# A change to a kernel

A Trainium2 kernel in raw Bass for eight cores. Each change is traced through the code before it is run; then its result is given, and at the end why.

## The inputs

From the reference program:

~~~python
D_MODEL = 1024
BATCH = 1
SEQ = 16384
DEPTH = 1
CHUNK = 64
D_A = D_MODEL
D_B = D_MODEL
GROUP = 64
CONV_A_WIDTH = 31
CONV_B_WIDTH = 3
D_FF = 4 * D_MODEL
N_ADA = 6
D_IN = 2 * D_A + 3 * D_B + 2 * D_MODEL
LN_EPS = 1e-5
DEEPNORM_ALPHA = (2.0 * DEPTH) ** 0.25
DEEPNORM_BETA = (8.0 * DEPTH) ** -0.25
kernel_name = "hybrid_conformer_shortconv_gated_block"
def setup_inputs(seed: int = 0) -> dict:
    key = jax.random.key(seed)
    ks = jax.random.split(key, 24)
    f32 = jnp.float32
    L, D = DEPTH, D_MODEL
    def nrm(k, shape, scale):
        return jax.random.normal(k, shape, f32) * scale
    return {
        "x": nrm(ks[0], (BATCH, SEQ, D), 1.0),
        "c": nrm(ks[1], (BATCH, D), 1.0),
        "w_ada": nrm(ks[2], (L, D, N_ADA * D), 0.2 * D ** -0.5),
        "b_ada": nrm(ks[3], (L, N_ADA * D), 0.02),
        "w_in": nrm(ks[4], (L, D, D_IN), D ** -0.5),
        "b_in": nrm(ks[5], (L, D_IN), 0.02),
        "conv_a_w": nrm(ks[6], (L, CONV_A_WIDTH, D_A), CONV_A_WIDTH ** -0.5),
        "conv_a_b": nrm(ks[7], (L, D_A), 0.02),
        "ln_a_g": 1.0 + nrm(ks[8], (L, D_A), 0.02),
        "ln_a_b": nrm(ks[9], (L, D_A), 0.02),
        "w_a_out": nrm(ks[10], (L, D_A, D), D_A ** -0.5),
        "b_a_out": nrm(ks[11], (L, D), 0.02),
        "conv_b_w": nrm(ks[12], (L, CONV_B_WIDTH, D_B), CONV_B_WIDTH ** -0.5),
        "w_b_out": nrm(ks[13], (L, D_B, D), D_B ** -0.5),
        "w_o": nrm(ks[14], (L, D, D), DEEPNORM_BETA * D ** -0.5),
        "b_o": nrm(ks[15], (L, D), 0.02),
        "ln1_g": 1.0 + nrm(ks[16], (L, D), 0.02),
        "ln1_b": nrm(ks[17], (L, D), 0.02),
        "w_up": nrm(ks[18], (L, D, D_FF), D ** -0.5),
        "b_up": nrm(ks[19], (L, D_FF), 0.02),
        "w_down": nrm(ks[20], (L, D_FF, D), DEEPNORM_BETA * D_FF ** -0.5),
        "b_down": nrm(ks[21], (L, D), 0.02),
        "ln2_g": 1.0 + nrm(ks[22], (L, D), 0.02),
        "ln2_b": nrm(ks[23], (L, D), 0.02),
    }
~~~

## The kernel

This version passes the check below. Parts that the changes do not touch are left out, as marked.

~~~python
import numpy as np
import concourse.bass as bass
import concourse.mybir as mybir
from concourse.bass_utils import run_bass_kernel_spmd
F32 = mybir.dt.float32
BF16 = mybir.dt.bfloat16
AF = mybir.ActivationFunctionType
ALU = mybir.AluOpType
NCORES = 8
D = 1024
KC = 8
SEQ = 16384
TPC = SEQ // NCORES
NB = 2
TB = TPC // NB
NS = TB // 512
NT = TB // 128
HALO = 32
R = 8
NPH = TB // R
HC = HALO // R
PW = NPH + HC
TW = R * PW
# ... lines 24 to 29 stand in the diff
LN_AT = [11, 8]
NORM_AT = [{**{("x", 12 + i): [i] for i in range(12)}, **{("g", i): [12 + i] for i in range(4)}},
           {**{("x", 9 + i): [2 * i, 2 * i + 1] for i in range(7)}, ("g", 0): [14], ("g", 1): [15]}]
SILU_AT = [{**{("x", 14 + i): [i] for i in range(10)}, **{("g", i): [10 + i] for i in range(6)}},
           {**{("x", 10 + i): [2 * i, 2 * i + 1] for i in range(6)}, **{("g", i): [12 + i] for i in range(4)}}]
DFF = 4096
FC = DFF // 128
ALPHA = float(2.0 ** 0.25)
# ... lines 38 to 48 left out
    def step(self, key, by=1):
        self.n += by
        self.book[self.name, key] = self.n
        return self.h, by
    def at(self, key):
        return self.h, (1 if self.told is None else self.told[self.name, key])
class Line:
# ... lines 56 to 58 left out
    def wait_ge(self, sem, val):
        k = str(sem)
        if self.past.get(k, 0) < val:
            self.eng.wait_ge(sem, val)
            self.past[k] = val
def build_program(told=None):
    nc = bass.Bass("TRN2", target_bir_lowering=False)
    pe, act, dve, pool, sp = nc.tensor, nc.scalar, nc.vector, nc.gpsimd, nc.sync
    P, A, V, G, S = Line(pe), Line(act), Line(dve), Line(pool), Line(sp)
    book = {}
    def sem(name):
        return Sem(nc, name, book, told)
    def din(name, shape):
        return nc.dram_tensor(name, shape, F32, kind="ExternalInput").ap()
    xs = din("xs", [TPC + HALO, D])
# ... lines 74 to 76 left out
    bg_d = din("bg", [128, 2048])
    bc_d = din("bc", [128, 6144])
    w_ada = din("w_ada", [D, 6 * D])
    w_in = din("w_in", [D, 7 * D])
    w_a_out = din("w_a_out", [D, D])
    w_b_out = din("w_b_out", [D, D])
    w_o = din("w_o", [D, D])
    w_up = din("w_up", [D, DFF])
    w_down = din("w_down", [DFF, D])
    y = nc.dram_tensor("y", [TPC, D], F32, kind="ExternalOutput").ap()
    x1d = nc.dram_tensor("x1d", [TPC, D], F32, kind="Internal").ap()
# ... lines 88 to 91 left out
    HSZ = TW * KC * 2
    OFF_H = [A0, A0 + HSZ]
# ... lines 94 to 96 left out
    OFF_CB = A0 + 5 * HSZ
    OFF_WT = OFF_CB + 32768
    OFF_TMP = OFF_WT + 10240
    OFF_TQ = OFF_TMP + 16384
# ... lines 101 to 103 left out
    def sb(off, shape, dtype, name):
        made[0] += 1
        return nc.alloc_sbuf_tensor_at("%s_%d" % (name, made[0]), list(shape), dtype, offset=lo + off).ap()
# ... lines 107 to 115 left out
    bob = sb(o, [128, D], BF16, "bob"); o += 2048
    bdb = sb(o, [128, D], BF16, "bdb"); o += 2048
    g1b = sb(o, [128, D], F32, "g1b"); o += 4096
    g2b = sb(o, [128, D], F32, "g2b"); o += 4096
# ... lines 120 to 136 left out
    sums = sb(OFF_TQ + 2304, [128, 2, 128], F32, "sums")
    ssum = sb(OFF_TQ + 3328, [128, NPH], F32, "ssum")
    halo = [sb(OFF_TQ + 1280 + i * 512, [128, KC, R, HC], BF16, "halo") for i in range(2)]
    bank = [nc.alloc_psum_tensor("bank%d" % i, [128, 512], F32).ap() for i in range(8)]
    wb = [sb(W0 + i * 8192, [128, 8, 512], BF16, "wb") for i in range(NWB)]
    wlast = [sb(o_, [128, 8, 512], BF16, "wlast") for o_ in (OFF_WT, OFF_TMP + 4096)]
    identf = sb(OFF_TMP, [128, 128], F32, "identf")
    cst_f = sb(OFF_TMP + 1024, [128, 160], F32, "cstf")
# ... lines 145 to 152 stand in the diff
          [sb(OFF_CB + i * 4096, [128, D], F32, "xt") for i in range(6)]]
    xn = [[sb(OFF_WT + i * 2048, [128, D], BF16, "xn") for i in range(5)],
          [sb(OFF_CB + 24576 + i * 2048, [128, D], BF16, "xn") for i in range(3)]]
    u = [sb(OFF_U, [128, KC, TW], BF16, "u") for b in range(NB)]
    ur = [sb(OFF_UR, [128, 4, R, 2, PW], BF16, "ur") for b in range(NB)]
    sg = [sb(OFF_TMP + i * 2048, [128, 512], F32, "sg") for i in range(3)]
    cbuf = [sb(OFF_CB, [128, 4, 2 * R, NPH], F32, "cbuf") for b in range(NB)]
    wt2 = [sb(OFF_WT + i * 5120, [128, 4, LAGS, 128], BF16, "wt") for i in range(2)]
    cbf = [sb(OFF_TMP + 6144 + i * 1024, [128, 512], BF16, "cbf") for i in range(4)]
    csq = [sb(OFF_TMP + 10240 + i * 1024, [128, 512], BF16, "csq") for i in range(4)]
    mean = sb(OFF_TMP + 14336, [128, NPH], F32, "mean")
    rstd = sb(OFF_TMP + 14848, [128, NPH], F32, "rstd")
    msq = sb(OFF_TMP + 15360, [128, NPH], F32, "msq")
    u2 = [sb(OFF_UR, [128, KC, TB], BF16, "u2") for b in range(NB)]
    nb = [sb(o_, [128, 2 * R, NPH], BF16, "nb") for o_ in [OFF_TMP + 6144, OFF_TMP + 10240, OFF_WT, OFF_WT + 4096]]
    p = [sb(off, [128, KC, TW], BF16, "p") for off in (OFF_P, OFF_H[0])]
# ... lines 169 to 175 stand in the diff
    NX = [4, 5]
    h2n = [[sb(o_, [128, D], BF16, "h2n") for o_ in [OFF_WT + 8192, OFF_CACT]],
           [sb(o_, [128, D], BF16, "h2n") for o_ in [OFF_TMP + 12288, OFF_TMP + 14336]]]
    h2T = [sb(OFF_H[b], [128, KC, TB], BF16, "h2T") for b in range(NB)]
    fT = sb(OFF_P, [128, FC, TB], BF16, "fT")
    rr = [sb(o_, [128, 512], BF16, "rr") for o_ in [OFF_WT + 8192, OFF_WT + 9216, OFF_TAB, OFF_TAB + 1024]]
    x1r = [sb(o_, [128, D], F32, "x1r") for o_ in [OFF_H[0] + i * 4096 for i in range(4)] + [OFF_CB + 16384 + i * 4096 for i in range(4)]]
    gt = [sb(OFF_TMP + i * 2048, [128, 512], F32, "gt") for i in range(2)]
# ... lines 184 to 192 left out
        return xs[HALO + b * TB:HALO + (b + 1) * TB].rearrange("(n r) d -> r n d", r=R)[t]
    def halfcols(b, kc, s):
        return phases(hT[b][:, kc, :])[:, 4 * s:4 * s + 4, HC:PW]
    def pcols(b, t, j, c):
        r0, r1 = CH[b][c]
        return t[:, j, r0 * PW:r1 * PW] if b == 0 else phases(t[:, j, :])[:, r0:r1, HC:PW]
    def pview(b, ap, c):
        r0, r1 = CH[b][c]
# ... lines 201 to 209 stand in the diff
    d_ur = [[sem("d_ur%d_%d" % (jb, c)) for c in range(3)] for jb in range(4)]
    d_u2 = [sem("d_u2_%d" % jb) for jb in range(4)]
    d_wo = [sem("d_wo%d" % h) for h in range(2)]
    d_wl = [sem("d_wl%d" % i) for i in range(2)]
    d_xr = [sem("d_xr%d" % i) for i in range(5)]
    d_x1s = [sem("d_x1s%d" % i) for i in range(5)]
    d_x1r = [sem("d_x1r%d" % t) for t in range(NT)]
    d_y = [sem("d_y%d" % t) for t in range(NT)]
    d_yh = [sem("d_yh%d" % h) for h in range(2)]
    p_tr, p_ada, p_gate, p_val = sem("p_tr"), sem("p_ada"), sem("p_gate"), sem("p_val")
    p_cv, p_st, p_gb, p_cb = sem("p_cv"), sem("p_st"), sem("p_gb"), sem("p_cb")
    p_mg, p_mv, p_pj, p_up, p_dn, p_dw = sem("p_mg"), sem("p_mv"), sem("p_pj"), sem("p_up"), sem("p_dn"), sem("p_dw")
    a_c, a_sd, a_h, a_mo, a_sg, a_cq, a_rs, a_nb, a_hn, a_rr = (sem(n) for n in (
        "a_c", "a_sd", "a_h", "a_mo", "a_sg", "a_cq", "a_rs", "a_nb", "a_hn", "a_rr"))
    v_k, v_bs, v_st, v_rc, v_xn, v_h, v_mod, v_mo, v_pr, v_hl, v_wt, v_cb, v_ln, v_nm, v_dg = (sem(n) for n in (
        "v_k", "v_bs", "v_st", "v_rc", "v_xn", "v_h", "v_mod", "v_mo", "v_pr", "v_hl", "v_wt", "v_cb", "v_ln", "v_nm", "v_dg"))
    v_sg, v_v, v_tb, v_mg, v_x1, v_af, v_l1, v_f, v_gt, v_xr, v_y, v_g, v_wo = (sem(n) for n in (
        "v_sg", "v_v", "v_tb", "v_mg", "v_x1", "v_af", "v_l1", "v_f", "v_gt", "v_xr", "v_y", "v_g", "v_wo"))
    g_id, g_bias, g_x, g_xb = sem("g_id"), sem("g_bias"), sem("g_x"), sem("g_xb")
    WG, WX, WGB, WM, WU, WD = [0, 18], [4, 22], [8, 26], [10, 28], [36, 50], [44, 58]
    def wev(i, part=0):
        whole = not (i < 2 or 10 <= i < 18 or 28 <= i < 36)
        return (d_wa if whole or part == 0 else d_wb)[i % NWB].at(i)
# ... lines 233 to 247 left out
    def pe_program():
        def trans(key, src, n, ready, prev):
# ... lines 250 to 258 left out
            i.then_inc(*p_tr.step(key))
# ... lines 260 to 263 left out
        def cols(nts, one):
# ... lines 265 to 267 left out
            for i_, nt in enumerate(nts):
                P.wait_ge(*d_ada[nt if nt < 4 else 4 + nt % 2].at(nt))
                for j in range(4):
                    c_ = i_ * 4 + j
                    for kc in range(KC):
                        i = pe.matmul(bank[bi][:, c_:c_ + 1], wada[nt][:, kc, j * 128:(j + 1) * 128], cact[:, kc:kc + 1],
                                      start=(kc == 0), stop=(kc == KC - 1))
            i.then_inc(*p_ada.step(nts))
        def gate(nt):
            bi, was = take(("ada", nt), (v_g, nt))
# ... lines 278 to 284 stand in the diff
        def pair(kind, b, j, c, wa, wv):
            jj = j % 4
            key = (kind, b, j, c)
            P.wait_ge(*wev(wa, jj // 2))
            for e in hT_ready(b, CH[b][c][1]):
                P.wait_ge(*e)
            bi, was = take(key + ("g",), (a_sg, key))
            if was:
# ... lines 293 to 301 left out
        def stats(b, m):
# ... lines 303 to 306 left out
            for k, src in enumerate((cbf[2 * m % 4], csq[2 * m % 4], cbf[(2 * m + 1) % 4], csq[(2 * m + 1) % 4])):
                i = pe.matmul(bank[6][32 * k:32 * k + 32, :], smask, src, start=(m == 0), stop=(m == 7))
            i.then_inc(*p_st.step((b, m)))
        def spread(b):
            P.wait_ge(*v_ln.at((b, "sum")))
            P.wait_ge(*d_sums.at(0))
# ... lines 313 to 328 left out
        def gb(b, j, s, wg):
# ... lines 330 to 345 left out
            for n_, (k3, o0, o1, r0, dn) in enumerate(seq):
# ... lines 347 to 349 left out
        def branch(b, br, g, idx, w):
# ... lines 351 to 355 left out
            mm8(grp4(bank[bi]), lambda kc: wb[w % NWB][:, kc, jj * 128:(jj + 1) * 128], lambda kc: halfcols(b, kc, s), p_mg.step(key))
# ... lines 357 to 360 left out
            for kc in range(KC):
                if br == 0:
                    P.wait_ge(*v_v.at((b, kc, s)))
                else:
                    P.wait_ge(*d_u2[kc // 2].at(b))
# ... lines 366 to 371 left out
                P.wait_ge(*was[0].at(was[1]))
                P.wait_ge(*v_wo.at((h, 3)))
                P.wait_ge(*v_mg.at((b, 7, t // 4)))
                mm8(bank[bi], lambda kc: mg[b][:, kc, t * 128:(t + 1) * 128], lambda kc: wo[h][:, kc, :], p_pj.step((b, t, h)))
        def glu(b):
            n = 0
            for g in range(2):
                wa, wv = WG[b] + 2 * g, WG[b] + 2 * g + 1
# ... lines 380 to 388 stand in the diff
            n = 0
            for g in range(2):
                wx, wc = WX[b] + 2 * g, WX[b] + 2 * g + 1
                for jj in range(4):
                    for c in range(len(CH[b])):
                        pair("p", b, 4 * g + jj, c, wx, wc)
                        for q in CONV_AT[b].get(n, ()):
                            conv(b, q)
                            if q > 2 and q % 2 == 1:
                                stats(b, (q - 3) // 2)
# ... lines 399 to 407 stand in the diff
        def gbs(b):
            for g in range(2):
                for jj in range(4):
# ... lines 411 to 419 stand in the diff
            for g in range(4):
                wB, wA = WM[b] + 2 * g, WM[b] + 2 * g + 1
                for br, idx in ((0, 0), (0, 1), (1, 0), (0, 2), (1, 1), (0, 3), (1, 2), (1, 3)):
                    branch(b, br, g, idx, wB if br == 0 else wA)
                    for t in range(NT):
                        gq, i_ = divmod(t, 3)
                        if b == 0 and n == 9 * gq + 8 + 2 * i_:
# ... lines 427 to 438 left out
        def up(b):
            n = 0
            for g in range(8):
                w = WU[b] + g
                for jj in range(4):
                    for s in range(NS):
# ... lines 445 to 458 left out
        def down(b):
# ... lines 460 to 469 left out
            for gq in range(4):
                w = WD[b] + gq
                for t in range(NT):
                    if gq == 0:
                        if t < 6:
                            P.wait_ge(*held[t][0].at(held[t][1]))
                        elif b == 0:
# ... lines 477 to 483 left out
                    elif t == NT - 1:
# ... lines 485 to 510 left out
    def gb_by_act(j, s):
        return s == 0 or j * NS + s >= 6
# ... lines 513 to 515 left out
    for b_ in range(NB):
        for g_ in range(2):
            for c_ in range(len(CH[b_])):
                for jj_ in range(4):
                    sg_seq["u", b_, 4 * g_ + jj_, c_] = 0
# ... lines 521 to 523 left out
        for j_ in range(8):
            for s_ in range(NS):
                sg_seq["gb", b_, j_, s_] = 0
        for g_ in range(4):
            for br_, idx_ in ((0, 0), (0, 1), (1, 0), (0, 2), (1, 1), (0, 3), (1, 2), (1, 3)):
                sg_seq["m", b_, br_, g_, idx_] = 0
    sg_at = [*sg_seq]
    sg_seq = {k: i for i, k in enumerate(sg_at)}
# ... lines 532 to 541 left out
    def act_program():
        def root(sl, n, eps, key):
            A.wait_ge(*v_st.at(key))
            act.activation(sl[2][:n, :], sl[1][:n, 1:2], AF.Sqrt, bias=eps[:n, :], scale=1.0).then_inc(*a_sd.step(key))
        def evac0(i):
            key = ("h", 0, i)
            A.wait_ge(*p_tr.at(key))
# ... lines 549 to 557 left out
        def evac(kind, b, t, nd):
            key = (kind, b, t)
            sc, sh = (SC1, SH1) if kind == "h" else (SC2, SH2)
            A.wait_ge(*p_tr.at(key))
            A.wait_ge(*v_mod.at((2, 3, 0, 1) if kind == "h" else (8, 9)))
# ... lines 563 to 567 left out
        def modulate(c):
            r0, r1 = CH[0][c]
            A.wait_ge(*v_mod.at((2, 3, 0, 1)))
            A.wait_ge(*v_h.at(("h", 0, r1)))
            A.wait_ge(*a_h.at(("h", 0, r1)))
# ... lines 573 to 576 left out
        def gate(key, src, n, func, col, done):
            A.wait_ge(*done)
            if sg_free(key):
                A.wait_ge(*sg_free(key))
            act.activation(sg_of(key)[:, 0:n], src[:, 0:n], func, bias=pvec[:, PV_BIN + col:PV_BIN + col + 1], scale=1.0).then_inc(*a_sg.step(key))
        def pair(kind, b, j, c):
            key = (kind, b, j, c)
            gate(key, bank[bank_of[key + ("g",)]], pwidth(b, c), AF.Sigmoid if kind == "u" else AF.Identity,
                 (8 if kind == "u" else 32) + j, p_gate.at(key))
        def squares(b, q):
# ... lines 587 to 594 stand in the diff
                A.wait_ge(*v_mg.at((0, 7, 1)))
            A.wait_ge(*v_cb.at((b, q)))
            src = cbuf[b][:, q // 4, (q % 4) * 4:(q % 4) * 4 + 4, :]
            act.activation(grp4(cbf[t]), src, AF.Identity)
            act.activation(grp4(csq[t]), src, AF.Square).then_inc(*a_cq.step((b, q)))
        def silus(b, k):
            jb, hh, part = k // 4, (k // 2) % 2, k % 2
            A.wait_ge(*v_nm.at((b, 2 * jb + hh, 1)))
            if k == 0:
                A.wait_ge(*p_cv.at((b, 15)))
# ... lines 605 to 610 left out
        def norm(b, t):
            k = t % NX[b]
            sl = slB[t % 4]
            A.wait_ge(*v_rc.at(("x0", b, t, "nm")))
            if t > 1:
                A.wait_ge(*p_tr.at(("h2", b, t - 2)))
            elif b == 0 and t == 0:
                A.wait_ge(*d_u2[3].at(1))
                A.wait_ge(*d_u2[2].at(1))
# ... lines 620 to 631 left out
        def xc(b):
            n = 0
            for j in range(8):
                for c in range(len(CH[b])):
# ... lines 636 to 638 left out
                    if n == LN_AT[b]:
                        A.wait_ge(*v_ln.at((b, "var")))
# ... lines 641 to 644 left out
        def gbs(b):
            for j in range(8):
                for s in range(NS):
                    key = ("gb", b, j, s)
                    if gb_by_act(j, s):
                        gate(key, bank[bank_of[key]], 512, AF.Identity, 16 + j, p_gb.at(key))
                    n = j * NS + s
                    for k in SILU_AT[b].get(("g", n), ()):
                        silus(b, k)
        def merge(b):
            n = 0
            for g in range(4):
                for br, idx in ((0, 0), (0, 1), (1, 0), (0, 2), (1, 1), (0, 3), (1, 2), (1, 3)):
                    key = (b, br, g, idx)
                    j = 2 * g + idx // 2
                    gate(("m",) + key, bank[bank_of[("mg",) + key]], 512, AF.Sigmoid, (48 if br == 0 else 40) + j, p_mg.at(key))
# ... lines 661 to 678 left out
        def up(b):
            for n in range(64):
                fc = n // 2
                A.wait_ge(*p_up.at((b, n)))
                if n > 3:
                    A.wait_ge(*v_f.at((b, n - 4)))
                elif b == 0 and n == 0:
                    A.wait_ge(*p_tr.at(("h2", 0, 7)))
                    A.wait_ge(*d_x1s[3].at((0, 7)))
                    A.wait_ge(*a_hn.at((0, 7)))
# ... lines 689 to 693 left out
        A.wait_ge(*d_pvec.at(0))
        act.activation(cact, pvec[:, PV_C:PV_C + 8], AF.Silu).then_inc(*a_c.step(0))
        A.wait_ge(*v_k.at("eps2"))
# ... lines 697 to 711 left out
    def dve_program():
# ... lines 713 to 721 left out
        def recip(sl, n, key, nm=False):
# ... lines 723 to 725 left out
            if nm:
                dve.tensor_scalar(sl[3][:n, :], sl[1][:n, 0:1], sl[2][:n, 0:1], -1.0, ALU.mult, ALU.mult).then_inc(*v_rc.step(key + ("nm",)))
        def xnorm(b, i):
# ... lines 729 to 731 left out
            if i >= m:
                V.wait_ge(*p_tr.at(("h", b, i - m)))
            elif b == 1:
                V.wait_ge(*a_nb.at((0, 15)))
            dve.tensor_scalar(xn[b][i % m][:n, :], xt[b][k][:n, :], sl[1][:n, 0:1], sl[2][:n, 0:1],
                              ALU.subtract, ALU.mult).then_inc(*v_xn.step((b, i)))
# ... lines 738 to 741 left out
        def evac0(i):
            key = ("h", 0, i)
            V.wait_ge(*p_tr.at(key))
# ... lines 745 to 753 left out
        def evac(kind, b, t, nd):
            key = (kind, b, t)
            sc, sh = (SC1, SH1) if kind == "h" else (SC2, SH2)
            V.wait_ge(*p_tr.at(key))
            psb = bank[7].bitcast(BF16).rearrange("p (k t) -> p k t", k=8)
            for kc in range(KC - nd, KC):
                out = hT[1][:, kc, t * PW + HC:(t + 1) * PW] if kind == "h" else h2T[b][:, kc, t * 128:(t + 1) * 128]
                i = dve.tensor_scalar(out, psb[:, kc, :], modT[:, sc + kc:sc + kc + 1], modT[:, sh + kc:sh + kc + 1], ALU.mult, ALU.add)
            i.then_inc(*v_h.step(key))
        def mod(nts, c_, dst, one):
            V.wait_ge(*p_ada.at(nts))
            return dve.scalar_tensor_tensor(modT[:, dst:dst + 8], bank[bank_of["cols", nts]][:, c_:c_ + 8], 1.0 if one else 0.0,
                                            pvec[:, PV_BADA + dst:PV_BADA + dst + 8], ALU.add, ALU.add)
        def gate(nt, gb):
            half = nt % 2
            V.wait_ge(*p_ada.at(nt))
            gh = gb[:, half * 512:(half + 1) * 512]
            dve.scalar_tensor_tensor(gh, bank[bank_of["ada", nt]], 1.0 / ALPHA, gh, ALU.mult, ALU.add).then_inc(*v_g.step(nt))
        def gate_bias(i, gb):
            V.wait_ge(*d_bg[i].at(0))
            dve.tensor_scalar(gb, gb, 1.0, 1.0 / ALPHA, ALU.add, ALU.mult).then_inc(*v_g.step(("bias", i)))
            V.wait_ge(v_g.h, v_g.n)
        def modulate(c):
# ... lines 777 to 779 left out
            for kc in range(5):
                view = hT[0][:, kc, r0 * PW:r1 * PW]
                i = dve.tensor_scalar(view, view, modT[:, SC1 + kc:SC1 + kc + 1], modT[:, SH1 + kc:SH1 + kc + 1], ALU.mult, ALU.add)
            i.then_inc(*v_mo.step(c))
        def pair(kind, b, j, c):
            key = (kind, b, j, c)
            dst = u[b] if kind == "u" else p[b]
# ... lines 787 to 789 left out
            dve.scalar_tensor_tensor(pcols(b, dst, j, c), pview(b, bank[bank_of[key + ("v",)]], c), pvec[:, col:col + 1],
                                     pview(b, sg_of(key), c), ALU.add, ALU.mult).then_inc(*v_pr.step(key + ("s",)))
            if b == 0:
                c0, c1 = CH[0][c][0] * PW, CH[0][c][1] * PW
                hv = phases(dst[:, j, c0:c1])[:, :, 0:HC]
                V.wait_ge(v_pr.h, v_pr.n)
                dve.tensor_scalar(hv, hv, mask_col, None, ALU.mult).then_inc(*v_pr.step(key + ("m",)))
# ... lines 797 to 802 left out
        def build_wt(b, q):
# ... lines 804 to 807 left out
            dve.tensor_tensor(wt2[q % 2].rearrange("p a m (c q) -> p (a m) c q", q=R), tab, msk, ALU.mult).then_inc(*v_wt.step((b, q)))
        def conv(b, q):
            V.wait_ge(*p_cv.at((b, q)))
            dve.tensor_tensor(cbuf[b][:, q // 4, (q % 4) * 4:(q % 4) * 4 + 4, :], grp4(bank[bank_of["cv", b, q]]),
                              pvec[:, PV_CAB + q * 4:PV_CAB + q * 4 + 4].unsqueeze(2).broadcast_to([128, 4, NPH]), ALU.add).then_inc(*v_cb.step((b, q)))
            if q + 2 < 16:
                build_wt(b, q + 2)
        def ln_sums(b):
            V.wait_ge(*p_st.at((b, 7)))
# ... lines 817 to 824 stand in the diff
            V.wait_ge(v_ln.h, v_ln.n)
            dve.scalar_tensor_tensor(rstd, bank[7][:, NPH:2 * NPH], 1.0 / D, msq, ALU.mult, ALU.subtract).then_inc(*v_ln.step((b, "var")))
        def norm_sub(b, i):
            jb, hh, part = i // 4, (i // 2) % 2, i % 2
            v_ = cbuf[b][:, jb, hh * 8:(hh + 1) * 8, :]
            if part:
                V.wait_ge(v_nm.h, v_nm.n)
            dve.tensor_tensor(v_, v_, (rstd if part else mean).unsqueeze(1).broadcast_to([128, 8, NPH]),
                              ALU.mult if part else ALU.subtract).then_inc(*v_nm.step((b, 2 * jb + hh, part)))
        def build_dg3(b, j):
            dve.tensor_tensor(dg3[j % 2], ident.unsqueeze(1).broadcast_to([128, 3, 128]),
                              pvec[:, PV_CBW + j * 3:PV_CBW + j * 3 + 3].unsqueeze(2).broadcast_to([128, 3, 128]), ALU.mult).then_inc(*v_dg.step((b, j)))
        def glu(b):
            if b == 1:
                V.wait_ge(*p_mv.at((0, 0, 3, 3)))
                put_halo(0, u[1])
            n = 0
            for g in range(2):
                for c in range(len(CH[b])):
                    for jj in range(4):
                        pair("u", b, 4 * g + jj, c)
                        if b == 0 and n == 0:
# ... lines 847 to 857 stand in the diff
        def xc(b):
            if b == 0:
                V.wait_ge(*d_wtab.at(0))
                V.wait_ge(*p_tr.at(("h", 0, 8)))
# ... lines 862 to 867 stand in the diff
                for c in range(len(CH[b])):
                    pair("p", b, j, c)
                    for q in CONV_AT[b].get(n, ()):
                        conv(b, q)
                    if n == LN_AT[b]:
                        ln_sums(b)
                        ln_var(b)
                    if n == LN_AT[b] + 1:
                        V.wait_ge(*a_rs.at(b))
                        dve.reciprocal(rstd, rstd).then_inc(*v_ln.step((b, "rstd")))
                        V.wait_ge(v_ln.h, v_ln.n)
                        build_dg3(b, 0)
# ... lines 880 to 888 stand in the diff
                keep_halo(1, p[0])
        def gbs(b):
            for j in range(8):
                for s in range(NS):
                    key = ("gb", b, j, s)
                    n = j * NS + s
                    if not gb_by_act(j, s):
                        V.wait_ge(*p_gb.at(key))
                        col = PV_BIN + 16 + j
                        dve.tensor_scalar(sg_of(key), bank[bank_of[key]], pvec[:, col:col + 1], None, ALU.add).then_inc(*v_sg.step(key))
                        V.wait_ge(v_sg.h, v_sg.n)
                    else:
                        V.wait_ge(*a_sg.at(key))
                    V.wait_ge(*p_cb.at((b, j, s)))
                    dve.tensor_tensor(v[b][:, j, s * 512:(s + 1) * 512], bank[bank_of["cb", b, j, s]], sg_of(key), ALU.mult).then_inc(*v_v.step((b, j, s)))
                    if s == NS - 1 and j + 2 < 8:
# ... lines 905 to 913 stand in the diff
            V.wait_ge(*d_wo[h].at(0))
            part = wo[h][:, 2 * k:2 * k + 2, :]
            dve.tensor_tensor(part, part, g1b[:, h * 512:(h + 1) * 512].unsqueeze(1).broadcast_to([128, 2, 512]), ALU.mult).then_inc(*v_wo.step((h, k)))
        def merge(b):
            n = 0
            for g in range(4):
                for br, idx in ((0, 0), (0, 1), (1, 0), (0, 2), (1, 1), (0, 3), (1, 2), (1, 3)):
# ... lines 921 to 925 left out
                    V.wait_ge(*d_u2[0].at(b))
                    V.wait_ge(*d_u2[1].at(b))
                    if v_mg.n:
                        V.wait_ge(v_mg.h, v_mg.n)
                    if br == 0:
                        dve.tensor_tensor(tb[s], src, sg_of(("m",) + key), ALU.mult).then_inc(*v_tb.step(key))
                    else:
                        dve.scalar_tensor_tensor(tb[2], src, pvec[:, PV_BAO + j:PV_BAO + j + 1], sg_of(("m",) + key),
                                                 ALU.add, ALU.mult).then_inc(*v_tb.step(key))
# ... lines 935 to 947 left out
        def affine(dst, sl, gcol, bcol):
            dve.scalar_tensor_tensor(dst, dst, sl[1][:, 0:1], gcol, ALU.subtract, ALU.mult).then_inc(*v_af.step(v_af.n))
            V.wait_ge(v_af.h, v_af.n)
            return dve.scalar_tensor_tensor(dst, dst, sl[2][:, 0:1], bcol, ALU.mult, ALU.add)
        def p3(b, t, lag, lags):
# ... lines 953 to 961 left out
            if lag == lags[1]:
                recip(slA[t % 4], 128, ("x1", b, t))
                V.wait_ge(*d_bc.at(0))
# ... lines 965 to 971 left out
        def up(b):
            for n in range(64):
# ... lines 974 to 977 left out
                dve.tensor_tensor(fT[:, fc, s * 512:(s + 1) * 512], rr[n % 4], rr[n % 4], ALU.mult).then_inc(*v_f.step((b, n)))
# ... lines 979 to 981 left out
        def down(b):
            def resid(h, t):
                hs = slice(h * 512, (h + 1) * 512)
                V.wait_ge(*p_dn.at((b, h, t)))
                if b == 0 and h == 0 and t == 0:
                    V.wait_ge(*p_tr.at(("h2", 1, 7)))
                    V.wait_ge(*d_x1s[2].at((1, 7)))
                dve.tensor_tensor(gt[t % 2], bank[t], g2b[:, hs], ALU.mult).then_inc(*v_gt.step((b, h, t)))
# ... lines 990 to 997 left out
            def out(t):
                recip(sl5[t], 128, ("y", b, t))
                V.wait_ge(*d_bc.at(1))
# ... lines 1001 to 1026 left out
        V.wait_ge(*d_cst.at(0))
        dve.tensor_copy(cmask, cst_f).then_inc(*v_k.step("cmask"))
        V.wait_ge(*d_pvec.at(0))
# ... lines 1030 to 1033 left out
            glu(b)
            xc(b)
            gbs(b)
            merge(b)
        for b in range(NB):
            up(b)
            down(b)
    def pool_program():
# ... lines 1042 to 1053 stand in the diff
            pool.dma_start(out=wb[i % NWB], in_=wsrc(w, r0, c0)).then_inc(*d_wa[i % NWB].step(i, 16))
        def first_half(i, w, c0):
            if i >= NWB:
                G.wait_ge(*wfree[i - NWB][0].at(wfree[i - NWB][1]))
            pool.dma_start(out=wb[i % NWB][:, :, 0:256], in_=wsrc(w, 0, c0, 256)).then_inc(*d_wa[i % NWB].step(i, 16))
        def other_half(i, w, c0):
            pool.dma_start(out=wb[i % NWB][:, :, 256:512], in_=wsrc(w, 0, c0, 256)).then_inc(*d_wb[i % NWB].step(i, 16))
        def merge_w(b, n):
            i, g = WM[b] + n, n // 2
            first_half(i, w_in, (6144 if n % 2 == 0 else 5120) + g * 256)
            other_half(i, w_b_out if n % 2 == 0 else w_a_out, g * 256)
        def up_w(b, g):
            whole(WU[b] + g, w_up, 0, g * 512)
        def down_w(b, n):
            whole(WD[b] + n, w_down, (n % 4) * 1024, (n // 4) * 512)
        def down_last(b):
            for i in range(2):
                pool.dma_start(out=wlast[i], in_=wsrc(w_down, (2 + i) * 1024, 512)).then_inc(*d_wl[i].step(b, 16))
        def bias(b, t):
            k = t % NX[b]
            G.wait_ge(*d_xr[k].at((b, t)))
            pool.tensor_tensor(x1[b][k], x1[b][k], bob, ALU.add).then_inc(*g_x.step((b, t)))
        def bias_down(b):
            for t in range(NT):
                G.wait_ge(*d_x1r[t].at(b))
                pool.tensor_tensor(x1r[t], x1r[t], bdb, ALU.add).then_inc(*g_xb.step((b, t)))
        def front(b):
            if b == 1:
                whole(WG[1], w_in, 0, 1024)
# ... lines 1083 to 1099 stand in the diff
        pool.affine_select(out=identf, in_=identf, pattern=[[-1, 128]], compare_op=ALU.is_equal,
                           fill=0.0, base=0, channel_multiplier=1).then_inc(*g_id.step(1))
        for nt in (2, 3, 0, 1):
            ada(nt)
        first_half(0, w_in, 1024)
        first_half(1, w_in, 0)
        other_half(0, w_in, 1280)
# ... lines 1107 to 1127 stand in the diff
        merge_w(1, 1)
        G.wait_ge(*a_nb.at((1, 3)))
        pool.dma_start(out=wo[0], in_=wsrc(w_o, 0, 0)).then_inc(*d_wo[0].step(0, 16))
        G.wait_ge(*a_nb.at((1, 7)))
        pool.dma_start(out=wo[1], in_=wsrc(w_o, 0, 512)).then_inc(*d_wo[1].step(0, 16))
        merge_w(1, 2)
        merge_w(1, 3)
        G.wait_ge(*g_bias.at("o"))
        bias(0, 0)
        bias(0, 1)
        merge_w(1, 4)
        bias(0, 2)
        merge_w(1, 5)
        bias(0, 3)
        bias(0, 4)
        merge_w(1, 6)
        bias(0, 5)
        merge_w(1, 7)
# ... lines 1146 to 1165 left out
        G.wait_ge(*a_hn.at((1, 6)))
        G.wait_ge(*d_x1s[3].at((1, 3)))
        G.wait_ge(*d_x1s[4].at((1, 4)))
        G.wait_ge(*d_x1s[0].at((1, 5)))
        G.wait_ge(*d_x1s[1].at((1, 6)))
        down_last(0)
        G.wait_ge(*g_bias.at("d"))
# ... lines 1173 to 1179 left out
        G.wait_ge(*p_dn.at((0, 1, 7)))
# ... lines 1181 to 1184 left out
    def sp_program():
        def load_x(b, i):
# ... lines 1187 to 1189 left out
            sp.dma_start(out=xt[b][k][:n, :], in_=src).then_inc(*d_x[b][k].step(i, 16))
        def relayout(b, jb, c):
            for j in (2 * jb, 2 * jb + 1):
                S.wait_ge(*v_pr.at(("u", b, j, c, "m" if b == 0 else "s")))
            if b == 1:
                S.wait_ge(*v_hl.at(("put", 0)))
            for r in range(*CH[b][c]):
                i = sp.dma_start(out=ur[b][GC * r:GC * (r + 1), jb], in_=u[b][:, 2 * jb:2 * jb + 2, r * PW:(r + 1) * PW])
                i.then_inc(*d_ur[jb][c].step(b, 16))
        def back(b, jb):
            S.wait_ge(*a_nb.at((b, 4 * jb + 3)))
            for q in range(R):
                i = sp.dma_start(out=u2[b][:, 2 * jb:2 * jb + 2, q * NPH:(q + 1) * NPH], in_=nb[jb][q:128:R])
                i.then_inc(*d_u2[jb].step(b, 16))
        def load_x1(b, t):
            k = t % NX[b]
            if t >= NX[b]:
                S.wait_ge(*a_hn.at((b, t - NX[b])))
                S.wait_ge(*d_x1s[k].at((b, t - NX[b])))
            elif b == 0:
                S.wait_ge(*d_u2[(2, 3, 1, 1)[t]].at(1))
                if t == 3:
                    S.wait_ge(*p_cv.at((1, 15)))
            else:
                if t < 2:
                    S.wait_ge(*a_hn.at((0, 4 + t)))
                    S.wait_ge(*d_x1s[t].at((0, 4 + t)))
                else:
                    S.wait_ge(*v_mg.at((1, 7, 1)))
            sp.dma_start(out=x1[b][k], in_=xrows(b, t)).then_inc(*d_xr[k].step((b, t), 16))
        def store_x1(b, t):
            k = t % NX[b]
            S.wait_ge(*v_l1.at((b, t)))
            sp.dma_start(out=drows(x1d, b, t), in_=x1[b][k]).then_inc(*d_x1s[k].step((b, t), 16))
        def down(b):
            for t in (4, 5, 6, 7, 0, 1, 2, 3):
                S.wait_ge(*d_x1s[t % NX[b]].at((b, t)))
                if b == 0:
                    S.wait_ge(*p_pj.at((1, 7, 1)))
                    S.wait_ge(*p_up.at((0, 63)))
                elif t < NT - 1:
                    S.wait_ge(*d_y[t].at(0))
                else:
                    S.wait_ge(*d_yh[0].at(0))
                    S.wait_ge(*d_yh[1].at(0))
                sp.dma_start(out=x1r[t], in_=drows(x1d, b, t)).then_inc(*d_x1r[t].step(b, 16))
            for t in range(NT - 1):
                S.wait_ge(*v_y.at((b, t, 1)))
                sp.dma_start(out=drows(y, b, t), in_=x1r[t]).then_inc(*d_y[t].step(b, 16))
            for h in range(2):
                hs = slice(h * 512, (h + 1) * 512)
                S.wait_ge(*v_y.at((b, NT - 1, h)))
                sp.dma_start(out=drows(y, b, NT - 1)[:, hs], in_=x1r[NT - 1][:, hs]).then_inc(*d_yh[h].step(b, 16))
        sp.dma_start(out=pvec, in_=pvec_d).then_inc(*d_pvec.step(0, 16))
        for i in range(9):
            load_x(0, i)
        sp.dma_start(out=cst_f, in_=cst_d[:, 0:160]).then_inc(*d_cst.step(0, 16))
        sp.dma_start(out=sums.rearrange("p a b -> p (a b)"), in_=cst_d[:, 160:416]).then_inc(*d_sums.step(0, 16))
        for b in range(NB):
            for g in range(2):
# ... lines 1250 to 1258 stand in the diff
                for i in range(4):
# ... lines 1260 to 1275 stand in the diff
            store_x1(0, t)
            load_x1(0, t + 4)
        for t in range(4, 8):
            store_x1(0, t)
        for t in range(5):
            load_x1(1, t)
        for t in range(3):
            store_x1(1, t)
# ... lines 1284 to 1286 left out
        S.wait_ge(*v_l1.at((1, 7)))
        sp.dma_start(out=bc, in_=bc_d[:, 2048:4096]).then_inc(*d_bc.step(1, 16))
        down(0)
        down(1)
        for t in range(NT - 1):
            S.wait_ge(*d_y[t].at(1))
        S.wait_ge(*d_yh[0].at(1))
        S.wait_ge(*d_yh[1].at(1))
# ... lines 1295 to 1301 left out
def kernel(x, c, w_ada, b_ada, w_in, b_in, conv_a_w, conv_a_b, ln_a_g, ln_a_b, w_a_out, b_a_out, conv_b_w, w_b_out,
           w_o, b_o, ln1_g, ln1_b, w_up, b_up, w_down, b_down, ln2_g, ln2_b):
    f = lambda a: np.ascontiguousarray(np.asarray(a, dtype=np.float32))
    x2 = f(x).reshape(SEQ, D)
# ... lines 1306 to 1317 left out
    caw = f(conv_a_w).reshape(31, D)
# ... lines 1319 to 1334 left out
    ba = f(b_ada).reshape(6, D)
    for i, sec in enumerate((0, 1, 3, 4)):
# ... lines 1337 to 1342 left out
    bg = np.ascontiguousarray(np.broadcast_to(np.concatenate([ba[2], ba[5]])[None, :], (128, 2 * D)))
    bcv = np.concatenate([f(v_).reshape(-1) for v_ in (ln1_g, ln1_b, ln2_g, ln2_b, b_o, b_down)])
    bcm = np.ascontiguousarray(np.broadcast_to(bcv[None, :], (128, 6 * D)))
    wts = dict(w_ada=f(w_ada).reshape(D, 6 * D), w_in=f(w_in).reshape(D, 7 * D), w_a_out=f(w_a_out).reshape(D, D),
               w_b_out=f(w_b_out).reshape(D, D), w_o=f(w_o).reshape(D, D), w_up=f(w_up).reshape(D, DFF),
               w_down=f(w_down).reshape(DFF, D))
    in_maps = []
    for k in range(NCORES):
        xsk = np.zeros((TPC + HALO, D), np.float32)
# ... lines 1352 to 1365 left out
    return out.reshape(1, SEQ, D).astype(np.float32)
~~~

## The check

Each version is built for the chip and then run in the instruction-level simulator with its race detector on. The run must end, and the outputs must be finite and agree with the reference within bounds. A version can fail by a data race, a semaphore race, a deadlock, NaN or inf, wrong values, a read of memory that it has not written, or a refusal by the build. The simulator fills memory that was never written with NaN and refuses most reads of bytes that still belong to an earlier tile. The race detector takes semaphore waits and drains, with what follows from them, as order. Queue order serves between TensorE's matmuls and transposes, except in the row-tile case below; on another engine it does not order a compute instruction's write after an earlier compute instruction's read, whatever the distance. It also counts as data races, when nothing orders them, two engines on one PSUM bank and 32-partition quadrant, reads included; two matmuls from different row tiles of one tiling mode into one bank and quadrant; and two Pool instructions in which different Q7 cores both read or both write the same 16 partitions, the cores being counted from each operand's start partition. A wait on an engine's compute instruction covers its earlier compute instructions. Most reads of SBUF or PSUM bytes last written under another tensor's name are refused, padding included.

## Change 1, to the kernel above

~~~diff
--- before.py
+++ after.py
@@ -24,6 +24,7 @@
 GC = 16
 NG = D // GC
 LAGS = 5
+GATE_AT = {8: 4, 10: 5, 12: 10, 14: 11}
 CH = [[(0, 3), (3, 6), (6, 8)], [(0, 4), (4, 8)]]
 CONV_AT = [{n: [q for q in ((3 * n + 1) // 2, (3 * n + 1) // 2 + 1)[:2 - n % 2] if q < 16] for n in range(11)},
            {n: [2 * n, 2 * n + 1] for n in range(8)}]
@@ -145,8 +146,10 @@
     wada = {}
     for nt in range(4):
         wada[nt] = sb(OFF_CB + nt * 8192, [128, 8, 512], BF16, "wada")
-    for nt in range(4, 12):
+    for nt in range(6, 10):
         wada[nt] = sb(OFF_H[1] + (nt % 2) * 8192, [128, 8, 512], BF16, "wada")
+    for i, nt in enumerate((4, 5, 10, 11)):
+        wada[nt] = sb(OFF_CB + i * 8192, [128, 8, 512], BF16, "wada")
     hT = [sb(OFF_H[b], [128, KC, TW], BF16, "hT") for b in range(NB)]
     xt = [[sb(o_, [128, D], F32, "xt") for o_ in
            [OFF_TMP + 12288] + [OFF_P + i * 4096 for i in range(4)] + [OFF_UR + i * 4096 for i in range(4)]],
@@ -169,7 +172,7 @@
     v = [sb(OFF_U, [128, KC, TB], BF16, "v") for b in range(NB)]
     mg = [sb(off, [128, KC, TB], BF16, "merged") for off in (OFF_P, OFF_CB + 16384)]
     tb = [sb(OFF_TMP + 6144 + i * 2048, [128, 512], F32, "tb") for i in range(3)]
-    bst = sb(OFF_TMP + 12288, [128, D], F32, "bstage")
+    bst = [sb(OFF_H[0] + i * 4096, [128, D], F32, "bstage") for i in range(2)]
     wo = [sb(OFF_CB + h * 8192, [128, 8, 512], BF16, "wo") for h in range(2)]
     x1 = [[sb(o_, [128, D], F32, "x") for o_ in [OFF_WT, OFF_WT + 4096, OFF_TMP + 12288, OFF_TAB]],
           [sb(o_, [128, D], F32, "x") for o_ in [OFF_WT, OFF_WT + 4096] + [OFF_TMP + i * 4096 for i in range(3)]]]
@@ -201,9 +204,11 @@
         return ap[:, 0:(r1 - r0) * PW] if b == 0 else ap[:, 0:(r1 - r0) * NPH].rearrange("p (r n) -> p r n", n=NPH)
     def pwidth(b, c):
         return (CH[b][c][1] - CH[b][c][0]) * (PW if b == 0 else NPH)
-    d_pvec, d_cst, d_sums, d_wtab, d_bc, d_bst = sem("d_pvec"), sem("d_cst"), sem("d_sums"), sem("d_wtab"), sem("d_bc"), sem("d_bst")
+    d_pvec, d_cst, d_sums, d_wtab, d_bc = sem("d_pvec"), sem("d_cst"), sem("d_sums"), sem("d_wtab"), sem("d_bc")
+    d_bst = [sem("d_bst%d" % i) for i in range(2)]
     d_bg = [sem("d_bg%d" % i) for i in range(2)]
     d_ada = [sem("d_ada%d" % i) for i in range(4)] + [sem("d_adah%d" % i) for i in range(2)]
+    d_gt = {nt: sem("d_gt%d" % nt) for nt in (4, 5, 10, 11)}
     d_wa = [sem("d_wa%d" % i) for i in range(NWB)]
     d_wb = [sem("d_wb%d" % i) for i in range(NWB)]
     d_x = [[sem("d_x%d_%d" % (b, i)) for i in range(len(xt[b]))] for b in range(NB)]
@@ -278,7 +283,7 @@
             if was:
                 P.wait_ge(*was[0].at(was[1]))
             P.wait_ge(*v_k.at("cactb"))
-            P.wait_ge(*d_ada[4 + nt % 2].at(nt))
+            P.wait_ge(*d_gt[nt].at(0))
             for kc in range(KC):
                 i = pe.matmul(bank[bi], cactb[:, kc, :], wada[nt][:, kc, :], start=(kc == 0), stop=(kc == KC - 1))
             i.then_inc(*p_ada.step(nt))
@@ -380,9 +385,8 @@
                 for c in range(len(CH[b])):
                     for jj in range(4):
                         pair("u", b, 4 * g + jj, c, wa, wv)
-                        if b == 0 and n == 18:
-                            gate(4)
-                            gate(5)
+                        if b == 1 and n in GATE_AT:
+                            gate(GATE_AT[n])
                         n += 1
                 wfree[wa] = wfree[wv] = (p_val, ("u", b, 4 * g + 3, len(CH[b]) - 1))
         def xc(b):
@@ -399,9 +403,9 @@
                         if n == LN_AT[b]:
                             stats(b, 7)
                             spread(b)
-                        if b == 0 and n == 8:
+                        if b == 0 and n == 12:
                             cols((6, 7), False)
-                        if b == 0 and n == 19:
+                        if b == 0 and n == 22:
                             cols((8, 9), True)
                         n += 1
                 wfree[wx] = wfree[wc] = (p_val, ("p", b, 4 * g + 3, len(CH[b]) - 1))
@@ -411,9 +415,6 @@
                     for s in range(NS):
                         j = 4 * g + jj
                         gb(b, j, s, WGB[b] + g)
-                        if b == 0 and j * NS + s == 11:
-                            gate(10)
-                            gate(11)
                 wfree[WGB[b] + g] = (p_gb, ("gb", b, 4 * g + 3, 1))
         def merge(b):
             n = 0
@@ -587,8 +588,6 @@
             t = q % 4
             if q > 3:
                 A.wait_ge(*p_st.at((b, q // 2 - 2)))
-            elif b == 1 and q == 2:
-                A.wait_ge(*g_bias.at("d"))
             elif b == 0 and q == 0:
                 A.wait_ge(*v_k.at("cmask"))
             elif b == 1 and q == 0:
@@ -817,8 +816,6 @@
             dve.tensor_reduce(ssum, grp4(bank[6]).rearrange("p s n -> p n s"), mybir.AxisListType.X, ALU.add).then_inc(*v_ln.step((b, "sum")))
         def ln_var(b):
             V.wait_ge(*p_st.at((b, "spread")))
-            if b == 1:
-                V.wait_ge(*g_bias.at("d"))
             dve.tensor_scalar(mean, bank[7][:, 0:NPH], 1.0 / D, None, ALU.mult).then_inc(*v_ln.step((b, "mean")))
             V.wait_ge(v_ln.h, v_ln.n)
             dve.tensor_tensor(msq, mean, mean, ALU.mult).then_inc(*v_ln.step((b, "msq")))
@@ -847,11 +844,11 @@
                             modulate(1)
                         if b == 0 and n == 4:
                             modulate(2)
-                        if b == 0 and n == 18:
-                            gate_bias(0, g1b)
-                            gate_bias(1, g2b)
-                            gate(4, g1b)
-                            gate(5, g1b)
+                        if b == 1 and n in GATE_AT:
+                            nt = GATE_AT[n]
+                            if nt % 2 == 0:
+                                gate_bias(nt // 10, (g1b, g2b)[nt // 10])
+                            gate(nt, (g1b, g2b)[nt // 10])
                         n += 1
             if b == 0:
                 keep_halo(0, u[0])
@@ -862,6 +859,7 @@
             build_wt(b, 0)
             build_wt(b, 1)
             if b == 1:
+                V.wait_ge(*g_bias.at("d"))
                 put_halo(1, p[1])
             n = 0
             for j in range(8):
@@ -880,9 +878,9 @@
                         build_dg3(b, 1)
                     for i in NORM_AT[b].get(("x", n), ()):
                         norm_sub(b, i)
-                    if b == 0 and n == 8:
+                    if b == 0 and n == 12:
                         mod((6, 7), 0, SH2, False).then_inc(*v_mod.step((6, 7)))
-                    if b == 0 and n == 19:
+                    if b == 0 and n == 22:
                         mod((8, 9), 0, SC2, True).then_inc(*v_mod.step((8, 9)))
                     n += 1
             if b == 0:
@@ -905,9 +903,6 @@
                         build_dg3(b, j + 2)
                     for i in NORM_AT[b].get(("g", n), ()):
                         norm_sub(b, i)
-                    if b == 0 and n == 11:
-                        gate(10, g2b)
-                        gate(11, g2b)
                     if b == 1 and n >= 8:
                         scale_wo((n - 8) // 4, n % 4)
         def scale_wo(h, k):
@@ -1042,12 +1037,19 @@
         def wsrc(w, r0, c0, n=512):
             return w.rearrange("(kc p) c -> p kc c", p=128)[:, r0 // 128:r0 // 128 + 8, c0:c0 + n]
         def ada(nt):
-            if nt in (6, 7):
-                G.wait_ge(*p_ada.at(nt - 2))
-            elif nt >= 8:
-                G.wait_ge(*p_ada.at((6, 7) if nt < 10 else (8, 9)))
+            if nt >= 8:
+                G.wait_ge(*p_ada.at((6, 7)))
             s_ = d_ada[nt if nt < 4 else 4 + nt % 2]
             pool.dma_start(out=wada[nt], in_=wsrc(w_ada, 0, nt * 512)).then_inc(*s_.step(nt, 16))
+        def gates():
+            G.wait_ge(*p_tr.at(("h", 1, 7)))
+            for nt in (4, 5, 10, 11):
+                pool.dma_start(out=wada[nt], in_=wsrc(w_ada, 0, nt * 512)).then_inc(*d_gt[nt].step(0, 16))
+        def biases():
+            for i, (dst, g_, nt) in enumerate(((bob, g1b, 5), (bdb, g2b, 11))):
+                G.wait_ge(*v_g.at(nt))
+                G.wait_ge(*d_bst[i].at(0))
+                pool.tensor_tensor(dst, bst[i], g_, ALU.mult).then_inc(*g_bias.step("od"[i]))
         def whole(i, w, r0, c0):
             if i >= NWB:
                 G.wait_ge(*wfree[i - NWB][0].at(wfree[i - NWB][1]))
@@ -1083,17 +1085,20 @@
                 whole(WG[1] + 1, w_in, 0, 0)
                 whole(WG[1] + 2, w_in, 0, 1536)
                 whole(WG[1] + 3, w_in, 0, 512)
+                gates()
             whole(WX[b], w_in, 0, 4096)
             whole(WX[b] + 1, w_in, 0, 3072)
+            if b == 1:
+                biases()
+            whole(WX[b] + 2, w_in, 0, 4608)
+            whole(WX[b] + 3, w_in, 0, 3584)
             if b == 0:
                 ada(6)
                 ada(7)
-            whole(WX[b] + 2, w_in, 0, 4608)
-            whole(WX[b] + 3, w_in, 0, 3584)
+            whole(WGB[b], w_in, 0, 2048)
             if b == 0:
                 ada(8)
                 ada(9)
-            whole(WGB[b], w_in, 0, 2048)
             whole(WGB[b] + 1, w_in, 0, 2560)
         pool.memset(identf, 1.0).then_inc(*g_id.step(0))
         G.wait_ge(g_id.h, 1)
@@ -1107,21 +1112,9 @@
         other_half(1, w_in, 256)
         whole(2, w_in, 0, 1536)
         whole(3, w_in, 0, 512)
-        ada(4)
-        ada(5)
         pool.dma_start(out=wtab.rearrange("p a b -> p (a b)"), in_=wtab_d).then_inc(*d_wtab.step(0, 16))
         front(0)
-        ada(10)
-        ada(11)
-        for n in range(4):
-            merge_w(0, n)
-        G.wait_ge(*v_g.at(5))
-        G.wait_ge(*d_bst.at(0))
-        pool.tensor_tensor(bob, bst, g1b, ALU.mult).then_inc(*g_bias.step("o"))
-        G.wait_ge(*v_g.at(11))
-        G.wait_ge(*d_bst.at(1))
-        pool.tensor_tensor(bdb, bst, g2b, ALU.mult).then_inc(*g_bias.step("d"))
-        for n in range(4, 8):
+        for n in range(8):
             merge_w(0, n)
         front(1)
         merge_w(1, 0)
@@ -1250,9 +1243,6 @@
                 for c in range(len(CH[b])):
                     for jb in (2 * g, 2 * g + 1):
                         relayout(b, jb, c)
-                if b == 0 and g == 0:
-                    for i, gb_ in enumerate((g1b, g2b)):
-                        sp.dma_start(out=gb_, in_=bg_d[:, i * D:(i + 1) * D]).then_inc(*d_bg[i].step(0, 16))
             for jb in range(4):
                 back(b, jb)
             if b == 0:
@@ -1260,16 +1250,17 @@
                     S.wait_ge(*a_nb.at((0, 2 * i + 1)))
                     load_x(1, i)
                 sp.dma_start(out=bc, in_=bc_d[:, 0:2048]).then_inc(*d_bc.step(0, 16))
-                S.wait_ge(*d_u2[1].at(0))
-                sp.dma_start(out=bst, in_=bc_d[:, 4096:5120]).then_inc(*d_bst.step(0, 16))
-                S.wait_ge(*g_bias.at("o"))
-                sp.dma_start(out=bst, in_=bc_d[:, 5120:6144]).then_inc(*d_bst.step(1, 16))
                 for i in range(4, 6):
                     S.wait_ge(*a_nb.at((0, 2 * i + 1)))
                     load_x(1, i)
                 for i in range(6, 8):
                     S.wait_ge(*v_xn.at((1, i - 6)))
                     load_x(1, i)
+                for i, gb_ in enumerate((g1b, g2b)):
+                    sp.dma_start(out=gb_, in_=bg_d[:, i * D:(i + 1) * D]).then_inc(*d_bg[i].step(0, 16))
+                S.wait_ge(*p_mg.at((0, 1, 3, 3)))
+                for i in range(2):
+                    sp.dma_start(out=bst[i], in_=bc_d[:, 4096 + i * D:4096 + (i + 1) * D]).then_inc(*d_bst[i].step(0, 16))
         for t in range(4):
             load_x1(0, t)
         for t in range(4):
~~~

### Trace

1. The hunks in order.
- `GATE_AT` is added: {8:4, 10:5, 12:10, 14:11}.
- `wada[6..9]` stay at `OFF_H[1]`; `wada[4,5,10,11]` move to `OFF_CB + i*8192`.
- `bst` becomes two tiles at `OFF_H[0]` and +4096, where it was one at `OFF_TMP + 12288`.
- `d_bst` becomes a pair, and `d_gt` adds four semaphores.
- PE `gate` waits on `d_gt[nt]`.
- The PE gates move from `glu(0)` and `gbs(0)` to `glu(1)`; `cols` moves to n = 12 and 22.
- The two `g_bias "d"` waits go from `squares` and `ln_var`.
- The DVE gates and `mod` move to match, and `xc(1)` gains a `g_bias "d"` wait.
- Pool gains `gates` and `biases`, and `front` is reordered.
- SP moves the `g1b`/`g2b` loads and the `bst` loads.

2. Sizes. NPH = 1024/8 = 128, PW = 132, TW = 1056 and HSZ = 1056*8*2 = 16896. `wada[6..9]` use two slots, 16384 bytes, which fit in `OFF_H[1]`. The four gate tiles take 32768 bytes from `OFF_CB`, exactly up to `OFF_WT`. The two `bst` tiles take 8192 bytes of `OFF_H[0]`. No region grows.

3. Do the gate DMAs overwrite live bytes at `OFF_CB`? Block 1's `xt` covers 0..24576 and its `xn` covers 24576..30720. `gates()` begins with `G.wait_ge(*p_tr.at(("h", 1, 7)))`. That transpose reads xn(1,7), which DVE writes after its reads of every earlier `xt`; the transposes of t = 5 and 6, in the other `xn` slots, precede it on PE. The bytes 30720..32768 were last in `cbuf[0]`, whose readers end at a_nb (0,15); `xnorm` for b = 1 waits on `a_nb.at((0, 15))`, so the chain covers them too.

4. What overwrites the gate tiles? `conv(1, q)` writes `cbuf[1]` on DVE after `p_cv.at((1, q))`. That matmul comes in `xc(1)`, after all of `glu(1)` on PE, and a wait on an engine's compute instruction covers its earlier compute instructions. `wo` is loaded after a_nb (1,3) and `mg[1]` comes later still. Ordered.

5. Are all four gates reached? `glu(1)` runs 2 groups x 2 chunks x 4 = 16 trips, n = 0..15. At 8, 10, 12 and 14 PE issues gates 4, 5, 10 and 11, each after that trip's pair. DVE runs pair, then gate, at the same n. Indices: 4//10 and 5//10 give `g1b`; 10//10 and 11//10 give `g2b`. `gate_bias` runs only for the even ones, 4 and 10, and waits on `d_bg` and on its own `v_g`. The odd gate touches the other half, already prepared by the same bias instruction.

6. Bank rotation: the interior of `take` is left out. What is printed passes `(v_g, nt)` as the release, and PE and DVE visit gates in matching order. The DVE gate waits only on `p_ada`, which PE can reach once earlier pairs are released. No cycle shows. Each gate is a complete eight-step group with `start=(kc == 0)`.

7. `cactb` is now read later, in `glu(1)`. Its allocation is left out. The one printed reuse of an address so named is `h2n[0]` at `OFF_CACT`, written by ACT's `norm(0, ·)` after `d_u2[3].at(1)`. That follows block 1's SiLU, hence `p_st` of block 1, hence the PE gates. No printed writer falls between.

8. `ada(6)` and `ada(7)` now issue without a wait. `OFF_H[1]` has no earlier printed occupant, since `xt[0]` lies in TMP, P and UR. `ada(8)` waits on `p_ada.at((6, 7))`, which protects both slots. Semaphore d_adah0 reaches 16 for tile 6 and 32 for tile 8, the second issued only after the first was consumed. `hT[1]` is evacuated after transposes that PE issues in `merge(0)`, past `cols((8, 9))`.

9. Could reordered weights block `cols`? `xc(0)` has 24 trips. At n = 12 PE already needs both `WX+2` and `WX+3`, and `ada(6)` and `ada(7)` come directly after them. `WGB` needs an older slot to be freed; NWB is left out. With four slots it waits for group 0 of `xc`, finished at n = 11. `ada(8)` then follows n = 12, in time for n = 22. `mod` on DVE sits at the same trips; at n = 12 it comes after `a_rs`, which depends on `spread` at n = 11, earlier on PE. No cycle.

10. The new `bst` at `OFF_H[0]`: SP waits on `p_mg.at((0, 1, 3, 3))`, the last gate matmul of `merge(0)`, and those matmuls are the last readers of `hT[0]`. The next tenant is `p[1]`, also `OFF_H[0]`. Could DVE write it before Pool reads `bst`? `xc(1)` has `V.wait_ge(*g_bias.at("d"))` before `put_halo(1, p[1])`. The "d" increment follows "o" on Pool, so both reads are covered.

11. Is there a cycle through that wait? Pool's `biases` needs `v_g` 5 and 11, met in `glu(1)`, and `d_bst`, met after `merge(0)`. Before it, WX[1] and WX[1]+1 need slots freed no later than `glu(1)` with four slots. `gates()` needs p_tr (h,1,7), in `merge(0)`, whose eight weight pairs were issued earlier; the x loads for it precede SP's new wait. SP's `relayout(1)` follows that wait, but `merge(0)` needs `back(0)` and those x loads, already issued. Nothing waits backwards.

12. The removed waits. `squares(1, 2)` writes `csq[2]` at `OFF_TMP + 12288`, and `mean` lies at +14336; both overlapped the old `bst` and no longer do. But the bst path also waited on `d_u2[1].at(0)`, and `nb[1]` occupies 10240..14336. Is that read still ordered? Yes: ACT at q = 0 waits on `v_mg.at((0, 7, 1))`, and DVE's merge waits on `d_u2[1].at(b)` before that. `mean` in block 1 is ordered after block 0's readers by `p_st` "spread", which follows `merge(0)`.

13. Other consumers. `bob` is read after Pool's existing wait on `g_bias` "o". `scale_wo` runs in `gbs(1)`, after DVE's "d" wait, which implies `v_g` 11 and so 4, 5 and 10. `g2b` in `down` has the same cover. SBUF operands on Pool and one PSUM input on DVE are legal, as the Trainium skill's PSUM page requires of VectorE. Bias columns 4096 and 5120 are `b_o` and `b_down`. Each new semaphore has one producer increment.

14. Weighing: no fault follows from the printed lines. The riskiest new access is `bst` under `p[1]`, closed by `V.wait_ge(*g_bias.at("d"))` in `xc(1)`; next is the gate DMA over `xn`/`xt`, closed by the `p_tr` wait. Residual doubt lies in the unseen `take` and the placement of `cactb`. The forecast is a pass.

Verdict before the run: it passes the check (chance of passing: 82 in 100).

### Result

The version passed the check.

## Why change 1 passed

A near version failed with a semaphore race:

~~~text
SemaphoreRace: Pool (I-11219) waits for semaphore $105 d_bst >= 16, which can be met by SP (I-11505) (incremented it to 16) and also by SP (I-11506) (incremented it to 32): on hardware the wait may pass after either.
~~~

From that version to this one:

~~~diff
--- before.py
+++ after.py
@@ -205,5 +205,6 @@
     def pwidth(b, c):
         return (CH[b][c][1] - CH[b][c][0]) * (PW if b == 0 else NPH)
-    d_pvec, d_cst, d_sums, d_wtab, d_bc, d_bst = sem("d_pvec"), sem("d_cst"), sem("d_sums"), sem("d_wtab"), sem("d_bc"), sem("d_bst")
+    d_pvec, d_cst, d_sums, d_wtab, d_bc = sem("d_pvec"), sem("d_cst"), sem("d_sums"), sem("d_wtab"), sem("d_bc")
+    d_bst = [sem("d_bst%d" % i) for i in range(2)]
     d_bg = [sem("d_bg%d" % i) for i in range(2)]
     d_ada = [sem("d_ada%d" % i) for i in range(4)] + [sem("d_adah%d" % i) for i in range(2)]
@@ -1048,5 +1049,5 @@
             for i, (dst, g_, nt) in enumerate(((bob, g1b, 5), (bdb, g2b, 11))):
                 G.wait_ge(*v_g.at(nt))
-                G.wait_ge(*d_bst.at(i))
+                G.wait_ge(*d_bst[i].at(0))
                 pool.tensor_tensor(dst, bst[i], g_, ALU.mult).then_inc(*g_bias.step("od"[i]))
         def whole(i, w, r0, c0):
@@ -1260,5 +1261,5 @@
                 S.wait_ge(*p_mg.at((0, 1, 3, 3)))
                 for i in range(2):
-                    sp.dma_start(out=bst[i], in_=bc_d[:, 4096 + i * D:4096 + (i + 1) * D]).then_inc(*d_bst.step(i, 16))
+                    sp.dma_start(out=bst[i], in_=bc_d[:, 4096 + i * D:4096 + (i + 1) * D]).then_inc(*d_bst[i].step(0, 16))
         for t in range(4):
             load_x1(0, t)
~~~

The place most easily broken is the pair of staging loads. SP issues both `bst` DMAs back to back, after `p_mg.at((0, 1, 3, 3))`, with no wait between them. In the near version both count on one `d_bst`, and Pool waits for 16 before computing `bob`. The message names that wait and two SP DMAs that can meet it, one bringing the count to 16 and the other to 32. The rule comes from the message, and the Trainium skill's DMA page gives the mechanism: up to 16 engines finish independently, so with two DMAs in flight on one semaphore the second's increments can fill the first's count. Pool could then read `bst[0]` before it has landed.

The passing version has `d_bst = [sem("d_bst%d" % i) for i in range(2)]`, and Pool waits on `d_bst[i].at(0)`, so only the matching load can meet each wait.

In the kernel before the change one `d_bst` served both loads safely: `S.wait_ge(*g_bias.at("o"))` stood between them, and that increment follows Pool's wait for the first load. The change removes that wait and orders the second load after neither Pool's wait nor the first load's completion, so a wait for the first load alone needs a semaphore of its own.

The staged bytes are kept from `p[1]` by `V.wait_ge(*g_bias.at("d"))` in `xc(1)`.

The trace in hindsight. The forecast was right. Steps 10 and 11 decided the memory side: the bst lifetime and the absence of a cycle. The decisive semaphore point got only "Each new semaphore has one producer increment" in step 13; the trace never noticed that dropping SP's wait on `g_bias` "o" is what makes Pool's wait for 16 on one shared `d_bst` unsafe. Recounted, HSZ 16896, the 32768 gate bytes, the 16 and 24 trips and the bias columns agree. Step 6 rested on the left-out interior of `take`, step 7 on the left-out `cactb`, steps 9 and 11 on an assumed four slots. The simulator pass settles these doubts for the check only; on a chip, not run.

To carry over. When a change issues two DMA loads back to back where a consumer's signal formerly separated them, check that each load the consumer waits for alone has its own semaphore, or that the later load is ordered after that wait or after the earlier load's completion, since otherwise a count on a shared one can be filled by the later load.
